# A change to a kernel

A Trainium2 kernel in Tile. Each change is traced through the code before it is run; then its result is given, and at the end why.

## The inputs

From the reference program:

~~~python
D_MODEL = 1024
BATCH = 1
SEQ = 512
DEPTH = 2
DEC_BATCH = 1
DEC_SEQ = 1024
PAST_LEN = 128
N_MIXERS = 2
N_A_LAYERS = (DEPTH + 1) // 2
N_B_LAYERS = DEPTH // 2
A_HEADS = 8
A_Q_LORA = 384
A_KV_LORA = 256
A_NOPE = 128
A_ROPE = 64
A_V = 128
A_WIDTH = A_HEADS * A_V
A_IN = A_Q_LORA + A_KV_LORA + A_ROPE + A_WIDTH
ROPE_THETA = 10000.0
Q_BLOCK = 128
B_WIDTH = 2 * D_MODEL
B_GROUPS = 8
B_GROUP_DIM = B_WIDTH // B_GROUPS
B_CHUNK = 128
B_IN = 3 * B_WIDTH
RMS_EPS = 1e-6
LN_EPS = 1e-5
kernel_name = "hybrid_mla_gmlp_encoder"
_first_inputs = setup_inputs
_narrow_inputs = setup_inputs
~~~

The reference program's inputs, by name, type and shape:

~~~text
x_prompt: float32 [1, 512, 1024]
x_sample: float32 [1, 1024, 1024]
norm_g: float32 [2, 1024]
final_g: float32 [1024]
a_w_in: float32 [1, 1024, 1728]
a_q_norm: float32 [1, 384]
a_kv_norm: float32 [1, 256]
a_w_q_up: float32 [1, 384, 1536]
a_w_kv_up: float32 [1, 256, 2048]
a_w_out: float32 [1, 1024, 1024]
b_w_in: float32 [1, 1024, 6144]
b_ln_g: float32 [1, 2048]
b_ln_b: float32 [1, 2048]
b_w_s: float32 [1, 8, 128, 128]
b_b_s: float32 [1, 8, 128]
b_w_out: float32 [1, 2048, 1024]
~~~

## The kernel

This version passes the check below. Parts that the changes do not touch are left out, as marked.

~~~python
from contextlib import ExitStack
import numpy as np
import concourse.bass as bass
import concourse.tile as tile
from concourse import mybir
from concourse.masks import make_identity
F32 = mybir.dt.float32
F32R = mybir.dt.float32r
AF = mybir.ActivationFunctionType
ALU = mybir.AluOpType
AX = mybir.AxisListType
D = 1024
KD = D // 128
# ... lines 14 to 18 left out
C = 512
V_NG0, V_NG1, V_FG, V_QG, V_KVG, V_LG, V_LB = 0, 8, 16, 24, 27, 29, 45
N_VEC = 61
H = 384
LEFT = ("A11", "A12", "S2", "S1", "S3", "S4", "A22")
BANK = "XYXZXZX"
PV = 28
class Weights:
# ... lines 27 to 32 left out
    def _load(self, i):
# ... lines 34 to 38 left out
        t = self.pool.tile([128, 1024], F32, tag="w_raw", bufs=3, name="w_raw")
# ... lines 40 to 42 left out
    def _split(self, i):
        made = self.made.pop(i, None)
        raw, n = made(*self.raw.pop(i, ())) if made else self.raw.pop(i)
        hi = self.pool.tile([128, 1024], F32R, tag="w_hi", bufs=3, name="w_hi")
        lo = self.pool.tile([128, 1024], F32R, tag="w_lo", bufs=3, name="w_lo")
        self.nc.scalar.copy(hi[:, :n], raw[:, :n])
# ... lines 49 to 69 left out
def trunk_kernel(tc, A):
# ... lines 71 to 74 left out
    def open_pool(name, side="left", **kw):
        es_p = ExitStack()
        p = es_p.enter_context(tc.tile_pool(
            name=name, bufs=1, side=side, reuse_waits="tile", **kw))
        opened[name] = es_p
        return p
    def close_pool(name):
        opened.pop(name).close()
    srcs = {}
    for i in range(14):
        srcs["wa", i] = A["wa"][i]
# ... lines 86 to 90 left out
    for G in range(2):
# ... lines 92 to 100 left out
    def step(fn, *keys):
        prog.append((keys, fn))
    st = {}
    def mm_tile(name="mm"):
        return st["ps"].tile([128, C], F32, tag=st["mm"], bufs=4, name=name)
    def big_tile(name="big"):
        return st["ps"].tile([128, 2 * C], F32, tag="big", bufs=2, name=name)
    def tmp(name="tmp", dtype=F32):
        return st["tp"].tile([128, C], dtype, tag="tmp", bufs=5, name=name)
# ... lines 110 to 115 left out
    def split(hi, lo, src):
        act.copy(hi, src)
# ... lines 118 to 122 left out
    def token_pow(ms, n_feat, eps, n=4):
        dve.tensor_scalar(out=ms[:, :n], in0=ms[:, :n], scalar1=1.0 / n_feat, scalar2=eps,
                          op0=ALU.mult, op1=ALU.add)
        r = st["tp"].tile([128, 4], F32, tag="rstd", bufs=4, name="rstd")
        pool_e.tensor_tensor(out=r[:, :n], in0=ms[:, :n], in1=st["mhalf"][:, :n], op=ALU.pow)
        return r
    def ms_tile():
        return st["tp"].tile([128, 4], F32, tag="ms", bufs=2, name="ms")
    def split_tmp(src):
        t = tmp("sh", F32R), tmp("sl", F32R)
# ... lines 133 to 135 left out
        ps = mm_tile("ps_n")
# ... lines 137 to 139 left out
    def norm_r(parts, n_feat, eps=RMS_EPS):
        ps = ones_mm(parts)
        dg = tmp("dg")
# ... lines 143 to 146 left out
    def norm_d(r):
        dg = tmp("dg")
# ... lines 149 to 152 left out
        ps = mm_tile("ps_st")
# ... lines 154 to 159 left out
        ps = mm_tile("ps_bc")
# ... lines 161 to 164 left out
    def sq_acc(acc, src, first, on_dve=False):
        if first:
            s = acc
        elif st["acc_n"] == 4:
            s = st["ap"].tile([128, C], F32, tag="sq", bufs=2, name="sq")
        else:
            s = tmp("sq")
# ... lines 172 to 177 left out
    def vec(i):
        return st["vec"][:, i:i + 1]
    def new_acc():
        return st["ap"].tile([128, C], F32, tag="acc", bufs=st["acc_n"], name="acc")
    def setup():
        st["W"] = Weights(nc, open_pool("w", side="right"), srcs, order, 1, 3)
        st["ps"], st["mm"] = open_pool("psum", space=bass.MemoryType.PSUM), "mm"
        const = open_pool("const")
        st["tp"] = open_pool("tmp")
        st["dram"] = open_pool("dram", space=bass.MemoryType.DRAM)
        st["ident"] = const.tile([128, 128], F32, name="ident")
        make_identity(nc, st["ident"])
        ones = tmp("ones")
        dve.memset(ones[:, :128], 1.0)
        st["onesr"] = const.tile([128, 128], F32R, name="onesr")
        act.copy(st["onesr"], ones[:, :128])
# ... lines 194 to 198 left out
        st["vec"] = const.tile([128, N_VEC], F32, name="vec")
        nc.sync.dma_start(out=st["vec"], in_=A["vec"])
        st["const"] = const
        act.copy(st["mhalf"], st["mhalf"])
        for g in range(3):
            for k in range(KD):
                st["x1d", g, k] = st["dram"].tile([128, C], F32, name=f"x1_{g}_{k}")
# ... lines 206 to 208 left out
    def ksl(k):
        return slice(k * 128, (k + 1) * 128)
    class AIn:
        def __init__(self, b, n_ch):
            self.b, self.n_ch = b, n_ch
        def open_in(self, side):
            st["ip", self.b] = st["ap"] = open_pool("in" + self.b, side=side)
# ... lines 216 to 218 left out
        def load_split(self, k, c, sq_on_dve=False):
            b, ip = self.b, st["ip", self.b]
            acc = st["acc", b, c]
            x = tmp("x")
            nc.sync.dma_start(out=x, in_=xsrc(b, k, c))
            hi = ip.tile([128, C], F32R, name=f"h_hi{k}_{c}")
            lo = ip.tile([128, C], F32R, name=f"h_lo{k}_{c}")
            act.activation(out=hi, in_=x, func=AF.Copy, scale=vec(V_NG0 + k))
            dve.scalar_tensor_tensor(
                out=lo, in0=x, scalar=vec(V_NG0 + k), in1=hi.bitcast(F32),
# ... lines 229 to 231 left out
        def stats0(self, c):
            st["n0", self.b, c] = split_tmp(st.pop(("acc", self.b, c)))
        def stats1(self, c):
            if self.b == "s":
                st["r0", self.b, c] = rstd_of(st.pop(("acc", self.b, c)), D)
            else:
                r = norm_r(st.pop(("n0", self.b, c)), D)
                st["n1", self.b, c] = norm_d(r)
        def stats2(self, c):
            if self.b == "s":
                bc = bcast_rstd(st.pop(("r0", self.b, c)))
            else:
                bc = ones_mm(st.pop(("n1", self.b, c)))
            t = st["ip", self.b].tile([128, C], F32, name=f"rbc{c}")
            act.copy(t, bc)
            st["rbc", self.b, c] = t
        def mm(self, f, c):
            wh, wl = st["W"].get(("wa", f))
            ps = mm_tile()
            mm3(ps, [(wh[:, ksl(k)], wl[:, ksl(k)], *st["h", self.b, k, c]) for k in range(KD)])
            st["aps", self.b, f, c] = ps
        def evac(self, f, c):
            b, n_ch = self.b, self.n_ch
            ps = st.pop(("aps", b, f, c))
            rbc = st["rbc", b, c]
            cc = slice(c * C, (c + 1) * C)
            if f < 5:
                if c == 0:
                    st["raw", b, f] = st["gp", b].tile(
                        [128, n_ch * C], F32, tag="g", bufs=8, name="raw")
                raw = st["raw", b, f][:, cc]
                dve.tensor_tensor(out=raw, in0=ps, in1=rbc, op=ALU.mult)
# ... lines 264 to 267 left out
            elif f == 5:
                kr = tmp("kr")
                dve.tensor_tensor(out=kr, in0=ps, in1=rbc, op=ALU.mult)
                cos, sin = tmp("cos"), tmp("sin")
                nc.sync.dma_start(out=cos, in_=A["cos"][:, cc])
                nc.sync.dma_start(out=sin, in_=A["sin"][:, cc])
                u = tmp("rope")
# ... lines 275 to 284 left out
            else:
                if c == 0:
                    st["gate", b, f - 6] = st["gp", b].tile(
                        [128, n_ch * C], F32, tag="g", bufs=8, name="gate")
                t = tmp("gt")
                dve.tensor_tensor(out=t, in0=ps, in1=rbc, op=ALU.mult)
                act.activation(out=st["gate", b, f - 6][:, cc], in_=t, func=AF.Silu)
        def lat0(self, kv, c):
            st["l0", self.b, kv, c] = split_tmp(st.pop(("lacc", self.b, bool(kv), c)))
        def lat1(self, kv, c):
            n = 256 if kv else 384
            if self.b == "s":
                st["l1", self.b, kv, c] = rstd_of(st.pop(("lacc", self.b, bool(kv), c)), n)
            else:
                st["l1", self.b, kv, c] = norm_d(norm_r(st.pop(("l0", self.b, kv, c)), n))
        def lat2(self, kv, c):
            b = self.b
            bc = (bcast_rstd if b == "s" else ones_mm)(st.pop(("l1", b, kv, c)))
            cc = slice(c * C, (c + 1) * C)
            for f in (3, 4) if kv else (0, 1, 2):
                raw = st["raw", b, f][:, cc]
                dve.scalar_tensor_tensor(out=raw, in0=raw, scalar=vec(V_QG + f), in1=bc,
# ... lines 307 to 312 left out
    def a_in_s():
        a = AIn("s", 2)
        def begin():
            st["gp", "s"] = open_pool("gates", side="right")
            st["lp", "s"] = open_pool("lats", side="right")
            st["krp", "s"] = open_pool("krs")
            a.open_in("left")
            W = st["W"]
            st["w0"] = [[W.pool.tile([128, 1024], F32R, tag="w_" + x, bufs=3, name="w0" + x)
                         for x in ("hi", "lo")] for _ in range(3)]
# ... lines 323 to 333 left out
        def k_step(k, c):
            def fn():
                if c == 0:
                    raw = st["W"].pool.tile([128, 384], F32, tag="w_raw", bufs=3, name="w0raw")
                    nc.sync.dma_start(out=raw, in_=A["wa0"][k])
                a.load_split(k, c, sq_on_dve=(c == 0))
                if c == 0:
                    for f in range(3):
                        split(st["w0"][f][0][:, ksl(k)], st["w0"][f][1][:, ksl(k)], raw[:, ksl(f)])
                if c == 1 and k == 0:
                    t = [big_tile(), big_tile()]
                    for f in range(3):
                        st["aps", "s", f, 1] = t[f // 2][:, (f % 2) * C:(f % 2 + 1) * C]
                if c == 0 or k < 4:
                    for f in range(3):
                        mm_part(f, c, [k])
                elif k == 7:
                    for f in range(3):
                        mm_part(f, c, range(4, 8))
            return fn
        for k in range(KD):
            step(k_step(k, 0))
        for k in range(KD):
# ... lines 357 to 375 left out
        for f in range(3, 14):
            for c in range(2):
                step(lambda f=f, c=c: a.mm(f, c), ("wa", f))
# ... lines 379 to 382 left out
        step(lambda: close_pool("ins"))
    def a_in_p(first):
        a = AIn("p", 1)
        def begin():
            close_pool("lats")
            a.open_in("right")
        prep = [begin] + [lambda k=k: a.load_split(k, 0) for k in range(KD)]
        prep.append(lambda: a.stats0(0))
        def begin2():
            close_pool("krs")
            st["gp", "p"] = open_pool("gatep")
            st["lp", "p"] = st["krp", "p"] = open_pool("latp")
# ... lines 395 to 403 left out
        steps = []
        for f in range(14):
            if f == 12:
                steps += first
            steps.append((lambda f=f: a.mm(f, 0), ("wa", f)))
            steps += [(e,) for e in extra.get(f, [])]
            if f >= 2:
                steps.append((lambda f=f: a.evac(f, 0),))
        return prep, steps
    def attention(b, n_ch):
# ... lines 414 to 416 left out
        def begin():
            ap = st["at", b] = open_pool("att" + b)
# ... lines 419 to 421 left out
        def p_k(h, c):
            def fn():
                wh, wl = st["W"].get(("wh", h))
                ps = mm_tile()
                cc = slice(c * C, (c + 1) * C)
                mm3(ps, [(wh[:, ksl(3 + k)], wl[:, ksl(3 + k)],
                          st["lat", b, 3 + k][0][:, cc], st["lat", b, 3 + k][1][:, cc])
                         for k in range(2)])
                if c == 0:
                    st["k", h] = [st["at", b].tile([128, T], F32R, tag="k" + x, bufs=2, name="k" + x)
                                  for x in "hl"]
                split(st["k", h][0][:, cc], st["k", h][1][:, cc], ps)
            return fn, ("wh", h)
        def p_q(h, c):
            def fn():
                wh, wl = st["W"].get(("wh", h))
                ps = mm_tile()
                cc = slice(c * C, (c + 1) * C)
                mm3(ps, [(wh[:, ksl(k)], wl[:, ksl(k)],
                          st["lat", b, k][0][:, cc], st["lat", b, k][1][:, cc])
                         for k in range(3)])
                st["q", h, c] = [st["at", b].tile([128, C], F32R, tag="q" + x, bufs=2, name="q" + x)
                                 for x in "hl"]
                split(st["q", h, c][0], st["q", h, c][1], ps)
            return fn, ("wh", h)
        def p_qr(p, c):
            cc = slice(c * C, (c + 1) * C)
            def f1():
# ... lines 450 to 454 left out
                qx, qs = st["qx"], st["qs"] = tmp("qx"), tmp("qs")
                act.copy(qx, ps)
# ... lines 457 to 463 left out
            def f3():
                qr = st["qx"]
                dve.tensor_tensor(out=qr, in0=qr, in1=st["qs"], op=ALU.add)
                for e in range(2):
                    t = st["at", b].tile([128, C], F32R, tag="qr", bufs=2 + n_ch, name="qr")
                    s, o = 64 * e, 64 * (1 - e)
                    act.copy(t[s:s + 64], qr[s:s + 64])
# ... lines 471 to 474 left out
        def p_v(p, i):
            def fn():
                wh, wl = st["W"].get(("wp", p))
                ps = mm_tile()
                for e in range(2):
                    tt = ksl(2 * i + e)
                    mm3(ps[:, e * 256:(e + 1) * 256],
                        [(st["lat", b, 3 + k][0][:, tt], st["lat", b, 3 + k][1][:, tt],
                          wh[:, 384 + k * 256:640 + k * 256], wl[:, 384 + k * 256:640 + k * 256])
                         for k in range(2)])
                t = [st["at", b].tile([128, 2, 256], F32R, tag=f"v{x}{i}", bufs=1, name="v" + x)
                     for x in "hl"]
                split(t[0].rearrange("p a b -> p (a b)"), t[1].rearrange("p a b -> p (a b)"), ps)
                st["v", p, i] = t
            return fn, ("wp", p)
        def scores(i):
# ... lines 491 to 493 left out
            for j2 in range(2):
# ... lines 495 to 497 left out
                cc = slice(kc * C, (kc + 1) * C)
# ... lines 499 to 506 left out
        def softmax1(i):
            s = st["s", i]
            sm = st["at", b].tile([128, 4, ns], F32, tag="sm", bufs=4, name="sm")
# ... lines 510 to 513 left out
            pt = st["at", b].tile([128, ns, T], F32, tag="p", bufs=2, name="p")
# ... lines 515 to 524 left out
        def transp(i):
            pt = st.pop(("p", i))[0].rearrange("p a b -> p (a b)")
            out = []
            for hf in range(2):
                ps = mm_tile("pst")
                for j in range(4):
                    pe.transpose(ps[:, ksl(j)], pt[:, ksl(hf * 4 + j)], st["ident"])
                out.append(ps)
            st["pst", i] = out
        def transp_evac(i):
            for j2, ps in enumerate(st.pop(("pst", i))):
                hf, e = (j2, i % 2) if n_ch == 2 else (0, j2)
                if e == 0:
                    st["pt", hf] = [st["at", b].tile([128, 4, 256], F32R, tag=f"pt{x}{hf}", bufs=1,
                                                     name="pt" + x) for x in "hl"]
                hi, lo = (t[:, :, ksl(e)] for t in st["pt", hf])
                split(hi, lo, ps.rearrange("p (a b) -> p a b", a=4))
        def pv(ci):
# ... lines 543 to 545 left out
            mm3(ps, [(st["v", h // 2, kt // 2][0][:, kt % 2, oh],
                      st["v", h // 2, kt // 2][1][:, kt % 2, oh],
                      st["pt", kt // 4][0][:, kt % 4, :], st["pt", kt // 4][1][:, kt % 4, :])
                     for kt in range(4 * n_ch)])
# ... lines 550 to 588 left out
        def main(weave, filler):
# ... lines 590 to 592 left out
            for i in range(n + 2):
                pc = pieces.get(i, [])
                if i >= n and filler:
                    step(*filler.pop(0))
# ... lines 597 to 625 left out
            step(lambda: close_pool("att" + b))
        return first, main
    class AOut:
        def __init__(self, b, n_ch, g0):
            self.b, self.n_ch, self.g0 = b, n_ch, g0
        def split_go(self, h, c):
            t = [st["go_pool"].tile([128, C], F32R, name=f"go{x}{h}") for x in "hl"]
            cc = slice(c * C, (c + 1) * C)
            split(t[0], t[1], st["gate", self.b, h][:, cc])
            st["go", self.b, h, c] = t
        def out(self, f, c):
            g = self.g0 + c
            x = tmp("x")
# ... lines 639 to 641 left out
            mm3(ps, [(wh[:, ksl(k)], wl[:, ksl(k)], *st["go", self.b, k, c]) for k in range(KD)])
# ... lines 643 to 647 left out
        def stats0(self, c):
            g = self.g0 + c
            st["n1", g] = split_tmp(st.pop(("acc1", g)))
        def stats(self, c):
            g = self.g0 + c
            r = norm_r(st.pop(("n1", g)), D)
            pool_e.tensor_copy(st["r1"][:, 4 * g:4 * g + 4], r)
    def b_setup():
        bp = st["b2"] = open_pool("b2", side="right")
# ... lines 657 to 660 left out
        st["h2a"] = open_pool("h2a", side="right")
        st["hq"] = open_pool("hq", side="right")
    def b_dram():
        dp = st["dram"]
        for vu in range(2):
            st["Sv", vu] = dp.tile([128, 4, 4, C], F32, name=f"sv{vu}")
        for i in range(16):
            st["Su", i] = dp.tile([128, 4, C], F32, name=f"su{i}")
        for k in range(KD):
            st["yd", k] = dp.tile([128, C], F32, name=f"yd{k}")
        for G in range(2):
            st["v2d", G] = dp.tile([128, 6, 2048], F32, name=f"v2d{G}")
            for d in range(16):
                st["sd", G, d] = dp.tile([128, 2 * H], F32, name=f"sd{G}_{d}")
    def b_bias(i):
        def fn():
            rs = mm_tile("rs")
            ones = tmp("ones")[:, :128]
            dve.memset(ones, 1.0)
            pe.matmul(rs, ones, st["wsT"][:, i * 4:(i + 1) * 4, :].rearrange("p a b -> p (a b)"),
                      start=True, stop=True)
            bs = tmp("bs")
            nc.sync.dma_start(out=bs, in_=A["bs"][:, i * C:(i + 1) * C].to_broadcast([128, C]))
            for j in range(8):
                d = 8 * i + j
                o = ksl(j // 2)
                dve.scalar_tensor_tensor(out=st["R"][:, d, :], in0=rs[:, o], scalar=vec(V_LB + d),
                                         in1=bs[:, o], op0=ALU.mult, op1=ALU.add)
        return fn
    def sums(o, x11, x12, x21, x22):
        for r, a, b, op in ((1, x21, x22, ALU.add), (0, o[1], x11, ALU.subtract),
# ... lines 692 to 707 stand in the diff
        vu, j = divmod(2 * n, PV)
        i, kt = divmod(j, 4)
        s, blk = AT[LEFT[i]]
        t = st["Sv", vu] if s else A["wv"][vu]
        return t[:, blk, kt:kt + 2, :].rearrange("p a b -> p (a b)")
    def bv_parts(G, q):
        hi, lo = st["W"].get(("bv", G, q // 2))
        o = slice(q % 2 * C, q % 2 * C + C)
        return hi[:, o], lo[:, o]
    def bu_src(G, n, j):
# ... lines 718 to 724 left out
        def m1(t, _):
            x = st["a", n, 1] = t
            o = [st["ws"].tile([128, 1024], F32, tag="su", bufs=4, name="su") for _ in range(2)]
            p = [t[:, h * C:(h + 1) * C] for t in o for h in range(2)]
            y = st.pop(("a", n, 0))
# ... lines 730 to 736 left out
        if j == 2:
            return None, lambda: (st.pop(("su", n)), 1024)
        return None, lambda: (st.pop(("a", n, 1))[:, C:], C)
# ... lines 740 to 742 left out
    def bu_parts(G, n, i):
        o = slice(PLACE[i][1] * C, PLACE[i][1] * C + C)
        return [t[:, o] for t in st["W"].get(bu_key(G, n, i))]
    def b_prep(G):
        Q = {}
        def load():
            for k in range(4):
                Q[k] = st["hq"].tile([128, 4, H], F32, name=f"hQ{k}")
                for j in range(2):
                    t0, t1 = 2 * H * G, 2 * H * (G + 1)
                    while t0 < t1:
                        g, o = divmod(t0, C)
                        h, q = divmod(t0 - 2 * H * G, H)
                        n = min(C - o, H - q, t1 - t0)
                        nc.sync.dma_start(out=Q[k][:, j + 2 * h, q:q + n],
                                          in_=st["x1d", g, k + 4 * j][:, o:o + n])
                        t0 += n
        def rb0(h):
            def fn():
                dg = tmp("dg")[:, :H]
                r = st["r1"][:, 6 * G + 3 * h:6 * G + 3 * h + 3]
                dve.tensor_tensor(out=dg.rearrange("p (a b) -> p a b", a=3),
                                  in0=st["ident"].unsqueeze(1).to_broadcast([128, 3, 128]),
                                  in1=r.unsqueeze(2).to_broadcast([128, 3, 128]), op=ALU.mult)
                t = tmp("sh", F32R), tmp("sl", F32R)
                split(t[0][:, :H], t[1][:, :H], dg)
                st["n2", h] = t
            return fn
        def rb1(h):
            def fn():
                a, b = st.pop(("n2", h))
                ps = mm_tile("ps_n")
# ... lines 775 to 782 stand in the diff
            hl = [t[:, j * H:(j + n) * H].rearrange("p (a b) -> p a b", a=n) for t in st[dst, k]]
            split(hl[0], hl[1], src)
        def first(k):
            def fn():
                q = Q[k]
# ... lines 788 to 794 stand in the diff
                split_to(k, "ga", 0, q[:, 0:2, :])
            return fn
        def second(k):
            def fn():
                q = Q[k]
                dve.tensor_tensor(out=q[:, 2, :], in0=q[:, 3, :], in1=q[:, 2, :], op=ALU.subtract)
                dve.tensor_tensor(out=q[:, 0, :], in0=q[:, 2, :], in1=q[:, 0, :], op=ALU.add)
                split_to(k, "ga", 2, q[:, 0:1, :])
            return fn
        def third(k):
            def fn():
                q = Q[k]
                x = tmp("t1")[:, :H].unsqueeze(1)
                dve.tensor_tensor(out=x, in0=q[:, 3:4, :], in1=q[:, 0:1, :], op=ALU.subtract)
                split_to(k, "ga", 3, x)
            return fn
        def fourth(k):
            def fn():
                q = Q[k]
                st["gb", k] = [st["h2b"].tile([128, 3 * H], F32R, tag=f"gb{e}{k}", bufs=1, name="gb" + e)
                               for e in "hl"]
                split_to(k, "gb", 0, q[:, 2:4, :])
            return fn
        def fifth(k):
            def fn():
                q = Q[k]
                dve.tensor_tensor(out=q[:, 1, :], in0=q[:, 1, :], in1=q[:, 0, :], op=ALU.subtract)
                split_to(k, "gb", 2, q[:, 1:2, :])
            return fn
        return [load] + [rb0(0), rb0(1), rb1(0), rb1(1)], [
            [f(k) for k in range(4)] for f in (first, second, third, fourth, fifth)]
    def right(i, k, o=slice(0, H)):
        t, j = (st["ga", k], i) if i < 4 else (st["gb", k], i - 4)
        return [a[:, j * H + o.start:j * H + o.stop] for a in t]
    def bank(role):
        return st["ps"].tile([128, C], F32, tag="x" if role == "X" else "y", bufs=4, name=role)
    def chain3(ps, lhs, rhs, first, last):
        (lh, ll), (rh, rl) = lhs, rhs
        pe.matmul(ps, lh, rh, start=first, stop=False, skip_group_check=True)
        pe.matmul(ps, lh, rl, start=False, stop=False, skip_group_check=True)
        pe.matmul(ps, ll, rh, start=False, stop=last, skip_group_check=True)
    def gather(i, ps, keep, new, n, sink):
        X, Y, Z = (ps.get(r) for r in "XYZ")
        def held(src):
            t = new("t")[:, :n]
            act.copy(t, src[:, :n])
# ... lines 841 to 843 left out
        elif i == 1:
            sink(0, 0, keep.pop("t1"), Y[:, :n])
# ... lines 846 to 849 left out
        elif i == 4:
            sink(1, 1, keep.pop("t5"), X[:, :n])
        elif i == 5:
            sink(0, 1, keep.pop("t2"), Z[:, :n])
        else:
            sink(1, 0, None, X[:, :n])
    def b_v(G):
        out = []
        for vu in range(2):
            banks = [{} for _ in range(3)]
            keeps = [{} for _ in range(3)]
            def sink_of(j, vu=vu):
                def sink(fi, th, held, ps):
                    tt, fc = 3 * th + j, 2 * vu + fi
                    if ("bn", tt) not in st:
                        st["bn", tt] = st["pv"].tile([128, 4, 6], F32, tag=f"bn{tt}", bufs=1, name="bn")
                    c = st["pv"].tile([128, C], F32, tag="c", bufs=5, name="c")
# ... lines 867 to 869 left out
                    act.activation(out=c, in_=ps, func=AF.Gelu)
                    dve.bn_stats(out=st["bn", tt][:, fc, :], in_=c)
                    nc.sync.dma_start(out=st["v2d", G][:, tt, fc * C:(fc + 1) * C], in_=c)
                return sink
            def new(_):
                return st["pv"].tile([128, C], F32, tag="t", bufs=4, name="t")
            for i in range(7):
                for k in range(4):
                    q = vu * PV + 4 * i + k
                    def fn(i=i, k=k, q=q, banks=banks, keeps=keeps, sink_of=sink_of, new=new):
                        w = bv_parts(G, q)
                        for j in range(3):
                            if k == 0 and i in (0, 1, 3):
                                banks[j][BANK[i]] = bank(BANK[i])
                            chain3(banks[j][BANK[i]], right(i, k, ksl(j)), w,
                                   k == 0 and i in (0, 1, 3), k == 3)
                        if k == 3:
                            for j in range(3):
                                gather(i, banks[j], keeps[j], new, C, sink_of(j))
                    out.append((fn, ("bv", G, q // 2)))
        def norm():
            mv = st["mv"]
            for tt in range(6):
                dve.bn_aggr(out=mv[:, tt, 0:2], in_=st.pop(("bn", tt)).rearrange("p a b -> p (a b)"))
            dve.tensor_scalar(out=mv[:, :6, 2], in0=mv[:, :6, 1], scalar1=LN_EPS, scalar2=None, op0=ALU.add)
            pool_e.tensor_tensor(out=mv[:, :6, 3], in0=mv[:, :6, 2], in1=st["mhalf"], op=ALU.pow)
        out.append((norm,))
# ... lines 897 to 909 stand in the diff
        def unit(n, func, outs, woven=()):
            banks, keep = {}, {}
            def sink(fi, th, held, ps):
                o = outs[fi]
                part = o[:, th * H:(th + 1) * H]
                if held is not None:
                    dve.tensor_tensor(out=part, in0=ps, in1=held, op=ALU.add)
                    if (fi, th) == (0, 1):
                        act.activation(out=o, in_=o, func=func)
                    elif fi:
                        act.activation(out=part, in_=part, func=func)
                else:
                    act.activation(out=part, in_=ps, func=func)
            for i in range(7):
                def fn(i=i):
                    wh, wl = bu_parts(G, n, i)
                    if i == 0:
                        for _ in range(2):
                            outs.append(st["pu"].tile([128, 2 * H], F32, tag="uo", bufs=6, name="uo"))
                    if i in (0, 1, 3):
                        banks[BANK[i]] = bank(BANK[i])
                    for k in range(4):
                        chain3(banks[BANK[i]][:, :H], (wh[:, ksl(k)], wl[:, ksl(k)]), right(i, k),
                               k == 0 and i in (0, 1, 3), k == 3)
# ... lines 934 to 940 stand in the diff
            def fn():
                d = 2 * p + e
                sv = st.pop("sv0", None) or new_sv()
                for h in range(2):
                    ps = bank("sv")
                    for j in range(3):
                        pe.matmul(ps[:, ksl(j)], st["vin", p][:, 3 * h + j, ksl(e)], st["wsT"][:, p, :],
                                  start=True, stop=True)
                    dve.scalar_tensor_tensor(
                        out=sv[:, h * H:(h + 1) * H].rearrange("p (a b) -> p a b", a=3),
                        in0=ps[:, :H].rearrange("p (a b) -> p a b", a=3),
                        scalar=vec(V_LG + d),
                        in1=st["R"][:, d:d + 1, :].to_broadcast([128, 3, 128]),
                        op0=ALU.mult, op1=ALU.add)
                dve.tensor_tensor(out=u[e], in0=sv, in1=u[e], op=ALU.mult)
            return fn
        def end(p, u, g):
            def fn():
                for e in range(2):
# ... lines 960 to 975 stand in the diff
            x = tmp("s")
            t0 = g * C
            while t0 < (g + 1) * C:
                G, o = divmod(t0, 2 * H)
                n = min(2 * H - o, (g + 1) * C - t0)
                nc.sync.dma_start(out=x[:, t0 - g * C:t0 - g * C + n], in_=st["sd", G, d][:, o:o + n])
                t0 += n
            hl = [st["pre"].tile([128, C], F32R, name=f"s{e}{d}") if d < pre else
                  st["po"].tile([128, C], F32R, tag="s" + e, bufs=24 if g else 15, name="s" + e)
                  for e in "hl"]
            split(hl[0], hl[1], x)
            st["sf", g, d] = hl
        return fn
    def b_out(g, extra, last):
        HC = C // 2
        ys = {}
        def fin0():
            st["f0"] = split_tmp(st.pop(("acc2", g)))
        def fin1():
            st["fr"] = norm_d(norm_r(st.pop("f0"), D))
        def fin2():
            bc = ones_mm(st.pop("fr"))
            if g == 0:
                st["bc0"] = st["hq"].tile([128, C], F32, name="bc0")
                act.copy(st["bc0"], bc)
# ... lines 1001 to 1008 stand in the diff
        def scale_out(bc, o):
            for f in range(KD):
                y = ys[f // 4][:, f % 4, o]
                dve.scalar_tensor_tensor(out=y, in0=y, scalar=vec(V_FG + f), in1=bc,
                                         op0=ALU.mult, op1=ALU.mult)
                nc.sync.dma_start(out=A["y"][f][:, g * C + o.start:g * C + o.stop], in_=y)
        def half_norm(hf, sq):
            ps = mm_tile("ps_st")
            for j in range(2):
                js = ksl(2 * hf + j)
# ... lines 1019 to 1024 left out
        def half_scale(hf):
            r = st.pop("hr")
            ps = mm_tile("ps_bc")
            for j in range(2):
                pe.matmul(ps[:, ksl(j)], r[:, j:j + 1].to_broadcast([128, 128]),
                          st["ident"], start=True, stop=True)
            scale_out(ps[:, :HC], slice(hf * HC, hf * HC + HC))
        def out(f, u, key, o):
            n = o.stop - o.start
# ... lines 1034 to 1039 stand in the diff
            for kk in range(KD):
                k = 8 * u + kk
                sh, sl = (t[:, o] for t in st["sf", g, k])
                pe.matmul(ps, wh[:, ksl(kk)], sh, start=(k == 0), stop=False)
                pe.matmul(ps, wh[:, ksl(kk)], sl, start=False, stop=False)
                pe.matmul(ps, wl[:, ksl(kk)], sh, start=False, stop=(k == 15))
            if u == 1:
                if g == 0:
                    y = tmp("y")
                elif f // 4 not in ys:
                    ys[f // 4] = st["po"].tile([128, 4, C], F32, tag="y", bufs=4, name="y")
# ... lines 1051 to 1055 left out
                if n == C:
                    sq_acc(st["acc2", g], y, f == 0)
                    if g == 0:
                        nc.sync.dma_start(out=st["yd", f], in_=y)
                    return
                sq = tmp("sq")[:, :n]
                act.activation(out=sq, in_=y, func=AF.Square)
                hf = o.start // HC
                if (f, hf) in ((6, 0), (7, 1)):
                    a = st["acc2", g][:, o]
                    pool_e.tensor_tensor(out=a, in0=a, in1=sq, op=ALU.add)
                else:
                    st["hsq"] = sq
        todo = [(f, "wbo", slice(0, C)) for f in range(KD)]
        if last:
# ... lines 1071 to 1077 stand in the diff
                if i == 8:
                    step((lambda: half_norm(0, st["hsq"])) if u == 0 else lambda: half_scale(0))
                for e in extra[:1]:
                    step(e)
                extra = extra[1:]
# ... lines 1083 to 1089 stand in the diff
    a_in_s()
    first_s, main_s = attention("s", 2)
    first_p, main_p = attention("p", 1)
    steps(first_s)
# ... lines 1094 to 1100 stand in the diff
        st["go_pool"] = st["ap"] = open_pool("outs0", side="right")
        st["acc_n"] = 2
    step(open_out0)
    weave = [(2 + i, lambda i=i: out_s.split_go(i, 0)) for i in range(KD)]
    main_p(weave, [(lambda f=f: out_s.out(f, 0), ("wao", f)) for f in range(2)])
    def open_out1():
# ... lines 1107 to 1115 stand in the diff
    for f in range(KD):
# ... lines 1117 to 1125 stand in the diff
                step(lambda: st.update(go_pool=st["op"]))
# ... lines 1127 to 1133 stand in the diff
    def open_prep():
        close_pool("outs0")
        close_pool("gates")
        b_setup()
        st["ap"], st["acc_n"] = st["hq"], 1
    step(open_prep)
    head, kinds = b_prep(0)
    rest = sum(kinds[1:], [])
    woven = [[lambda: out_s.stats(1), head[0]], head[1:3], head[3:5]] + [[f] for f in kinds[0]] + [rest[:2]]
    for f in range(KD):
        step(lambda f=f: out_p.out(f, 0), ("wao", f))
# ... lines 1145 to 1147 left out
    def open_b():
        close_pool("outp")
        close_pool("gatep")
        close_pool("psum")
        st["ps"], st["mm"] = open_pool("psumb", space=bass.MemoryType.PSUM), "y"
    def open_in():
        st["pre"] = open_pool("pre")
        st["h2b"] = open_pool("h2b")
        st["pv"] = open_pool("pv")
    def open_ug(G):
        close_pool("pv")
        st["pu"] = open_pool("pu")
    def open_su(G):
        close_pool("hq")
        if G == 0:
            st["ws"] = open_pool("ws", side="right")
    def open_out(G):
        close_pool("pu")
        close_pool("h2b")
        if G == 0:
            close_pool("ws")
            st["hq"] = open_pool("hq", side="right")
        else:
            close_pool("h2a")
            close_pool("b2")
        st["po"] = open_pool("po")
        st["ap"], st["acc_n"] = st["po"] if G else st["hq"], 1 + G
    def close_out():
# ... lines 1176 to 1182 stand in the diff
            step(*s)
            if rest:
                step(rest.pop(0))
            if i in late:
                step(late[i])
# ... lines 1188 to 1206 stand in the diff
        for k in keys:
            pass
    seq, live = [], []
    inst = {}
    prog2 = []
    for keys, fn in prog:
        ks = []
        for k in keys:
            if k not in live:
                live.append(k)
                if len(live) > 4:
                    live.pop(0)
# ... lines 1219 to 1225 left out
    for keys, fn in prog2:
# ... lines 1227 to 1234 left out
    for name in list(opened)[::-1]:
        close_pool(name)
# ... lines 1237 to 1243 left out
def _layout(I):
# ... lines 1245 to 1249 left out
    A["xs"] = I["x_sample"][0].T.reshape(KD, 128, TS)
    A["xp"] = I["x_prompt"][0].T.reshape(KD, 128, TP)
# ... lines 1252 to 1255 left out
    A["wa"] = np.stack([flat(kp(wi[:, f * 128:(f + 1) * 128])) for f in range(14)])
# ... lines 1257 to 1279 left out
    A["vec"] = np.concatenate([v.reshape(-1, 128).T for v in (
# ... lines 1281 to 1284 left out
def kernel(**inputs):
# ... lines 1286 to 1291 left out
    A["y"] = nc.dram_tensor("y", (KD, 128, TS + TP), F32, kind="ExternalOutput").ap()
# ... lines 1293 to 1297 left out
~~~

## The check

Each version is built for the chip and then run in the instruction-level simulator with its race detector on. The run must end, and the outputs must be finite and agree with the reference within bounds. A version can fail by a data race, a semaphore race, a deadlock, NaN or inf, wrong values, a read of memory that it has not written, or a refusal by the build. The simulator fills memory that was never written with NaN and refuses most reads of bytes that still belong to an earlier tile. Tile gives a tile its slot at its first write; tiles of one tag take their slots in the order in which the code first writes them, while other ready work may be reordered; a deadlock over slots is found when the kernel is built.

## Change 1, to the kernel above

~~~diff
--- before.py
+++ after.py
@@ -692,16 +692,18 @@
                             (2, x11, x21, ALU.subtract), (3, x12, o[0], ALU.subtract)):
             dve.tensor_tensor(out=o[r], in0=a, in1=b, op=op)
     def w_sums(u):
-        def fn():
-            vu, kt, hf = u // 8, u // 2 % 4, u % 2
-            o = slice(hf * 256, hf * 256 + 256)
-            t = st["ws"].tile([128, 4, 256], F32, tag="ws", bufs=2, name="ws")
+        vu, kt, hf = u // 8, u // 2 % 4, u % 2
+        o = slice(hf * 256, hf * 256 + 256)
+        def load():
+            t = st["wsum", u] = st["ws"].tile([128, 4, 256], F32, tag="ws", bufs=3 - vu, name="ws")
             nc.sync.dma_start(out=t, in_=A["wv"][vu][:, :, kt, o])
+        def make():
+            t = st.pop(("wsum", u))
             for r, a, b, op in ((3, 2, 3, ALU.add), (2, 0, 2, ALU.subtract),
                                 (0, 3, 0, ALU.subtract), (1, 1, 0, ALU.subtract)):
                 dve.tensor_tensor(out=t[:, r, :], in0=t[:, a, :], in1=t[:, b, :], op=op)
             nc.sync.dma_start(out=st["Sv", vu][:, :, kt, o], in_=t)
-        return fn
+        return load, make
     AT = {"A11": (0, 0), "A12": (0, 1), "A22": (0, 3),
           "S2": (1, 0), "S4": (1, 1), "S3": (1, 2), "S1": (1, 3)}
     def bv_src(n):
@@ -775,8 +777,8 @@
                 pe.matmul(ps[:, :H], st["onesr"], a[:, :H], start=True, stop=False)
                 pe.matmul(ps[:, :H], st["onesr"], b[:, :H], start=False, stop=True)
                 if h == 0:
-                    st["rbc1"] = st["hq"].tile([128, 2, H], F32, name="rbc")
-                act.copy(st["rbc1"][:, h, :], ps[:, :H])
+                    st["rbc1", G] = st["pre" if G else "hq"].tile([128, 2, H], F32, name="rbc")
+                act.copy(st["rbc1", G][:, h, :], ps[:, :H])
             return fn
         def split_to(k, dst, j, src):
             n = src.shape[1]
@@ -788,7 +790,7 @@
                 for j in range(2):
                     dve.scalar_tensor_tensor(
                         out=q[:, j:j + 3:2, :], in0=q[:, j:j + 3:2, :],
-                        scalar=vec(V_NG1 + k + 4 * j), in1=st["rbc1"],
+                        scalar=vec(V_NG1 + k + 4 * j), in1=st["rbc1", G],
                         op0=ALU.mult, op1=ALU.mult)
                 st["ga", k] = [st["h2a"].tile([128, 4 * H], F32R, tag=f"ga{e}{k}", bufs=1, name="ga" + e)
                                for e in "hl"]
@@ -897,13 +899,14 @@
         return out
     def b_ug(G, early):
         def load_v(p):
+            v = st["vin", p] = st["pu"].tile([128, 6, 256], F32, tag="vin", bufs=2, name="vin")
+            nc.sync.dma_start(out=v, in_=st["v2d", G][:, :, p * 256:(p + 1) * 256])
+        def norm_v(p):
             def fn():
-                v = st["pu"].tile([128, 6, 256], F32, tag="vin", bufs=2, name="vin")
-                nc.sync.dma_start(out=v, in_=st["v2d", G][:, :, p * 256:(p + 1) * 256])
+                v = st["vin", p]
                 for tt in range(6):
                     dve.tensor_scalar(out=v[:, tt, :], in0=v[:, tt, :], scalar1=st["mv"][:, tt, 0:1],
                                       scalar2=st["mv"][:, tt, 3:4], op0=ALU.subtract, op1=ALU.mult)
-                st["vin", p] = v
             return fn
         def new(_):
             return st["pu"].tile([128, H], F32, tag="t", bufs=4, name="t")
@@ -934,7 +937,8 @@
                     gather(i, banks, keep, new, H, sink)
                 step(fn, bu_key(G, n, i))
                 for s in woven[i:i + 1]:
-                    step(s)
+                    if s:
+                        step(s)
         def new_sv():
             return st["pu"].tile([128, 2 * H], F32, tag="sv", bufs=2, name="sv")
         def mix(p, u, e):
@@ -960,16 +964,15 @@
                     dve.tensor_tensor(out=u[e], in0=u[e], in1=g[e], op=ALU.mult)
                     nc.sync.dma_start(out=st["sd", G, 2 * p + e], in_=u[e])
             return fn
-        step(load_v(0))
-        step(lambda: st.update(sv0=new_sv()))
+        step(lambda: (load_v(0), st.update(sv0=new_sv())))
         for p in range(8):
             u, g = [], []
-            unit(2 * p, AF.Gelu, u)
+            unit(2 * p, AF.Gelu, u, ((), (), norm_v(0)) if p == 0 else ())
             if p < 7:
-                step(load_v(p + 1))
+                step(lambda p=p: load_v(p + 1))
             for e in range(2):
                 step(mix(p, u, e))
-            unit(2 * p + 1, AF.Silu, g, early if p == 7 else ())
+            unit(2 * p + 1, AF.Silu, g, early if p == 7 else ((), (), norm_v(p + 1)))
             step(end(p, u, g))
     def s_load(g, d, pre=0):
         def fn():
@@ -1001,8 +1004,10 @@
             else:
                 scale_out(bc, slice(0, C))
         def fin3(f):
-            y = tmp("y")
-            nc.sync.dma_start(out=y, in_=st["yd", f])
+            st["yl", f] = tmp("y")
+            nc.sync.dma_start(out=st["yl", f], in_=st["yd", f])
+        def fin4(f):
+            y = st["yl", f]
             dve.scalar_tensor_tensor(out=y, in0=y, scalar=vec(V_FG + f), in1=st["bc0"],
                                      op0=ALU.mult, op1=ALU.mult)
             nc.sync.dma_start(out=A["y"][f][:, :C], in_=y)
@@ -1034,6 +1039,7 @@
             wh, wl = st["W"].get(key)
             if u == 0:
                 st["ops", f] = mm_tile()
+            else:
                 st["xr", f] = tmp("xr")
                 nc.sync.dma_start(out=st["xr", f][:, :n], in_=st["x1d", g, f][:, o])
             ps = st["ops", f][:, :n]
@@ -1071,7 +1077,7 @@
             lo, hi = slice(0, HC), slice(HC, C)
             todo[6:] = [(6, "wbo", lo), (7, "wbo", lo), (7, "wbo", hi), (6, "wbo2", hi)]
         todo = [(i, *t, u) for i, t in enumerate(todo) for u in range(2)]
-        todo[1], todo[2] = todo[2], todo[1]
+        todo[:6] = todo[0:6:2] + todo[1:6:2]
         for i, f, nm, o, u in todo:
                 key = (nm, f, u)
                 step(lambda a=(f, u, key, o): out(*a), key)
@@ -1083,7 +1089,7 @@
         if last:
             step(lambda: half_norm(1, st["hsq"]))
             step(lambda: half_scale(1))
-        return [fin0, fin1, fin2] + [lambda f=f: fin3(f) for f in range(KD if g == 0 else 0)]
+        return [fin0, fin1, fin2], [[lambda f=f, fn=fn: fn(f) for f in range(KD)] for fn in (fin3, fin4)]
     def steps(lst):
         for s in lst:
             step(*s)
@@ -1094,7 +1100,26 @@
     prep_p, mm_p = a_in_p(first_p)
     weave = [(57 + (0 if i == 0 else min(1 + (i - 1) * 6 // 8, 7)), f) for i, f in enumerate(prep_p)]
     main_s(weave, [mm_p[0], mm_p[2]])
-    steps(mm_p[1:2] + mm_p[3:])
+    def open_sums():
+        if ("v2d", 0) not in st:
+            b_dram()
+        st["ws"] = open_pool("ws", side="right")
+    def sums_at(n, us):
+        if 0 <= n - 2 < len(us):
+            step(w_sums_of[us[n - 2]][1])
+        if 0 <= n < len(us):
+            step(w_sums_of[us[n]][0])
+    w_sums_of = [w_sums(u) for u in range(16)]
+    n = 0
+    for s in mm_p[1:2] + mm_p[3:]:
+        step(*s)
+        if len(s) > 1 and s[1][0] == "wa":
+            if n == 0:
+                step(open_sums)
+            sums_at(n, range(8))
+            if n == 9:
+                step(lambda: close_pool("ws"))
+            n += 1
     out_s, out_p = AOut("s", 2, 0), AOut("p", 1, 2)
     def open_out0():
         close_pool("inp")
@@ -1107,9 +1132,7 @@
         close_pool("latp")
         st["op"] = open_pool("outp")
         st["go_pool"] = open_pool("outs1")
-        st["ws"] = open_pool("ws")
-        b_dram()
-    sums_v = [w_sums(u) for u in range(16)]
+        open_sums()
     step(open_out1)
     for h in range(KD):
         step(lambda h=h: out_s.split_go(h, 1))
@@ -1117,9 +1140,9 @@
         for c in range(2):
             if f > 1 or c:
                 step(lambda f=f, c=c: out_s.out(f, c), ("wao", f))
-                for _ in range(2 if f in (3, 4) and c else 1):
-                    if sums_v:
-                        step(sums_v.pop(0))
+                sums_at(2 * f + c - 3, range(8, 16))
+                if 2 * f + c == 13:
+                    step(lambda: close_pool("ws"))
             if f == 7:
                 step(lambda: out_s.stats0(0)) if c == 0 else step(lambda: out_s.stats(0))
             if f == 2 and c == 0:
@@ -1127,7 +1150,6 @@
             if f > 1 and c or f > 5:
                 step(lambda i=(f - 2 if c else f): out_p.split_go(i, 0))
     def end_out_s():
-        close_pool("ws")
         close_pool("outs1")
     step(end_out_s)
     step(lambda: out_s.stats0(1))
@@ -1176,7 +1198,9 @@
         close_pool("po")
         close_pool("pre")
     step(open_b)
-    late = {1: lambda: out_p.stats0(0), 5: lambda: out_p.stats(0), 33: b_bias(0), 37: b_bias(1)}
+    head, kinds = b_prep(1)
+    late = {1: lambda: out_p.stats0(0), 5: lambda: out_p.stats(0), 33: b_bias(0), 37: b_bias(1),
+            41: lambda: (head[1](), head[2]()), 45: lambda: (head[3](), head[4]())}
     for G in range(2):
         step(open_in)
         for i, s in enumerate(b_v(G)):
@@ -1188,19 +1212,23 @@
             if i == 30:
                 step(lambda G=G: open_su(G))
         step(lambda G=G: open_ug(G))
-        npre = (1, 3)[G]
+        npre = (0, 3)[G]
         b_ug(G, [s_load(G, d, npre) for d in range(npre)])
         step(lambda G=G: open_out(G))
-        for d in range(npre, 16):
+        for d in range(npre, 8):
             step(s_load(G, d, npre))
+        tail = [lambda i=i, G=G: [s_load(G, d)() for d in range(i, i + 4)] for i in (8, 12)]
         if G == 0:
-            head, kinds = b_prep(1)
-            fin = b_out(0, [lambda: (head[0](), head[1](), head[2]())] + head[3:] + sum(kinds[:3], []), False)
+            fin, yio = b_out(0, tail + head[:1] + sum(kinds[:3], []), False)
             rest = sum(kinds[3:], [])
             step(close_out)
             late = {2 + 2 * i: f for i, f in enumerate(fin)}
+            for f in range(KD):
+                late[7 + 2 * f] = yio[0][f]
+                late[12 + 2 * f] = yio[1][f]
         else:
-            fin = b_out(1, [s_load(2, d) for d in range(16)], False)
+            pair = [lambda i=i: [s_load(2, d)() for d in (i, i + 1)] for i in (0, 2)]
+            fin, _ = b_out(1, tail + pair + [s_load(2, d) for d in range(4, 16)], False)
             b_out(2, fin, True)
     order = []
     for keys, _ in prog:
~~~

### Trace

1. Hunks in order.
- `w_sums`: split into `load` and `make`; tag "ws" gets bufs 3 - vu.
- `rbc1`: keyed by G; for G=1 it lives in pool "pre".
- `first`: reads that new key.
- `load_v`/`norm_v`: DMA and normalisation parted, tag "vin".
- `unit`: skips empty woven entries. The p loop weaves `norm_v`.
- `fin3`/`fin4`: load and scale of `yd` parted, a "tmp" slot held between.
- `out`: the "xr" load moves to u=1.
- `todo`: first six entries become three u=0, then three u=1.
- `b_out` return value becomes a pair.
- `open_sums`, `sums_at`: eight sums move into `mm_p`, eight stay in the out loop; "ws" is on the right side.
- `open_out1`, out loop, `end_out_s`: follow that.
- `late`: G=1's `rb0`/`rb1` run at b_v steps 41 and 45.
- Driver: npre is (0, 3), loads of d 8..15 move into `tail`, and `fin3`/`fin4` go into `late`.

2. `w_sums` in `mm_p`. Steps 1 and 3 onward are kept, so 12 of the 14 "wa" steps remain and n runs 0..11. At n=0 the pool opens and unit 0 loads; at n=2 unit 0 is made and unit 2 loads; at n=7 unit 7 loads and at n=9 it is made, then `close_pool("ws")`. Three tiles at most are live against bufs 3. "ws" sits above "inp" on the right and closes before `open_out0` closes "inp". `("v2d", 0) not in st` makes `b_dram` run once.

3. Out loop. `sums_at(2 * f + c - 3, range(8, 16))`: f=1, c=1 gives n=0, unit 8 loads; f=2, c=0 gives 1; f=6, c=0 gives 9, unit 15 is made; f=6, c=1 (value 13) closes "ws". bufs is 2 for vu=1. Three units are touched around each step, but `make` of n-2 is written before `load` of n, so two are live at once. The pool is above "outs0", which closes later in `open_prep`. This holds.

4. `vin`. `load_v(0)` fills tile 0, `norm_v(0)` runs at i=2 of unit 0, and `mix(0)` follows the whole unit. For p=3, `load_v(4)` comes after unit 6, `norm_v(4)` at i=2 of unit 7, and `mix(4)` after unit 8. For p=7 there is no load, and `early` takes the woven place. Tile p-1 had its last reader in `mix(p-1)`, before `load_v(p+1)`, so two slots are enough. `st["mv"]` is written by `norm` in b_v, the last b_v step.

5. `late` 41 and 45 in G=0. `rb0(h)` reads `st["r1"][:, 6:12]`; columns 8..11 come from `out_p.stats(0)` at `late` 5, columns 6..7 from `out_s.stats(1)` in `woven`. "tmp" holds two `sh`, two `sl` and the second `dg`: five of bufs 5; the first `dg` is dead by then. At 45 (q=45, i=4, k=1) tag "y" has three Z banks live until i=5, leaving one slot. `rb1(0)` uses it, `act.copy` frees it, `rb1(1)` uses it. Both only wait on work that precedes them. `head` is not rebound later, so the lambdas see `b_prep(1)`.

6. Does `st["rbc1", 1]` outlive "pre"? It is read in `first(k)`, among the extras of `b_out(0, ...)`; `close_out` follows. The extras count 2 + 1 + 12 = 15 against 16 todo entries, so none is dropped. For `b_out(1, ...)`: 2 + 2 + 12 = 16, which fits.

7. `fin3`/`fin4`. `late` keys: fin at 2, 4, 6; loads at 7, 9, ..., 21; scales at 12, 14, ..., 26. Load f=2 at 11 precedes scale f=0 at 12, so three "tmp" slots of five are held. `bc0` in "hq" is last read at 26, before `open_su` at 30.

8. `out` and `todo`. The list becomes f0u0, f1u0, f2u0, f0u1, f1u1, f2u1, then f3u0, f3u1 onward. Three accumulators in tag "y" are open, within bufs 4. In the last call, fin2's `ones_mm` takes the fourth and frees it after scaling. "xr" is written at u=1, before its use in the same call.

9. Driver, G=0, pool "po". The tiles are chosen by `st["pre"].tile(...) if d < pre else st["po"].tile([128, C], F32R, tag="s" + e, bufs=24 if g else 15, ...)`. That line is context, unchanged. With npre formerly 1, d=0 went to "pre" and 15 tiles (d=1..15) went to the 15 slots. With `npre = (0, 3)[G]`, `d < 0` is never true, so d=0..15 all go to tag "sh" and tag "sl": sixteen tiles in fifteen slots. Does an early release save the sixteenth?

10. Slot release. A tile frees its slot after all its readers. `st["sf", 0, 0]` is read at kk=0 of u=0 for every f, the last being f7u0. First writes on the tag go in code order, d=0..7 before `b_out`, 8..11 after f0u0, 12..15 after f1u0. Tiles 0..14 fill the slots. Tile 15 must wait for a release; tiles 0..7 have their last read in f7u0, tiles 8..14 in f7u1.

11. Who needs tile 15? f0u1, the fourth `out` call: at kk=7, k = 8 * 1 + 7 = 15. So f0u1 waits for `split` into tile 15, which waits for f7u0. Could scheduling run f7u0 first? Its accumulator comes from `mm_tile()`, tag "y", bufs 4. f0, f1, f2 hold three until their u=1 finishes, f3 may take the fourth. f4's first write needs one of these released, and each release needs a u=1 call, which reads k=15. Hence f4u0..f7u0 cannot begin, tile 0 is never released, and tile 15 is never written. The cycle closes on every schedule.

12. Does G=1 share this? npre=3 puts 13 tiles of g=1 in 24 slots; g=2 adds d=0..10 to reach 24, and d=11 waits for f7u0 of g=1, while its own readers are in `b_out(2)`. Nothing in b_out(1)'s matmuls reads it, so no cycle follows.

13. Space. "pre" for G=0 drops two 2048-byte tiles and gains 3072 bytes. The "ws" move cannot be totalled, since other tiles of those stretches are left out; growth is 12 KiB at most.

14. Weighing: the moves of the sums, `vin`, `rbc1`, "xr" and `fin3`/`fin4` all close. The slot count of tag "s" for g=0 does not: 16 live tiles in 15 slots, with the first consumer of the sixteenth standing before the last reader of the first. The expected failure is a deadlock over slots, found when the kernel is built. An unseen space refusal is the lesser possibility.

Verdict before the run: it deadlocks (chance of passing: 3 in 100).

### Result

The version deadlocked.

~~~text
DeadlockException: Deadlock detected!
Tile sh_12121 (needed by I-12123, InstTensorCopy from kernel.py::117) is waiting for a slot of tag 'sh' (without tag= or offset=, a tile's tag is its name) of pool 'po' (bufs=15); all of that tag's slots are held by sh_11969, sh_11975, sh_11981, sh_11987, sh_11993, sh_11999, sh_12005, sh_12011, sh_12048, sh_12054, sh_12060, sh_12066, sh_12103, sh_12109, sh_12115.
Tile w_hi_12229 (needed by I-12231, InstTensorCopy from kernel.py::48) is waiting for a slot of tag 'w_hi' (without tag= or offset=, a tile's tag is its name) of pool 'w' (bufs=3); all of that tag's slots are held by w_hi_12072, w_hi_12127, w_hi_12186.
Tile w_raw_12271 (needed by I-12272, InstDMACopy from kernel.py::41) is waiting for a slot of tag 'w_raw' (without tag= or offset=, a tile's tag is its name) of pool 'w' (bufs=3); all of that tag's slots are held by w_raw_12125, w_raw_12184, w_raw_12227.
If the tiles on a line above must be live at the same time, raise bufs= for their tag or give some of them another tag.
  line 1321, in kernel: with tile.TileContext(nc) as tc:
~~~

## Trying a fix

Steps 9 to 11 found it: sh_12121 is tile d=15, and the 15 named holders are d=0..14 of pool 'po'. The w_hi and w_raw waits follow. A sixteenth slot is needed; restoring npre=1 would instead enlarge "pre" throughout b_v.

~~~diff
--- before.py
+++ after.py
@@ -985,5 +985,5 @@
                 t0 += n
             hl = [st["pre"].tile([128, C], F32R, name=f"s{e}{d}") if d < pre else
-                  st["po"].tile([128, C], F32R, tag="s" + e, bufs=24 if g else 15, name="s" + e)
+                  st["po"].tile([128, C], F32R, tag="s" + e, bufs=24 if g else 16, name="s" + e)
                   for e in "hl"]
             split(hl[0], hl[1], x)
~~~

Sixteen slots hold d=0..15, so f0u1 no longer waits for f7u0. Space in b_out(0) balances: "po" gains 4096 bytes, "pre" goes from 4096 in the passing kernel to 3072, and "hq" loses the 3072 of rbc. For g=1 the five late loads d=11..15 match five slots freed by f7u0. The left-out lines around the moved sums are the remaining risk. Chance of passing: 87 in 100.

The patched version passed the check.

The run confirms that one more slot per tag ends the deadlock, and that the rest of the change builds and passes with it; the patched version was not run on a chip. The patch cures the fault for the check. It adds no order and gives up no part of the change, only 4096 bytes per partition in "po". No other place needs mending. The moves passed together, and no hunk was tested alone. The five late loads d=11..15 named in the try are loads of g=2, written during `b_out(1)`; the slots that f7u0 frees held tiles of g=1.

## Why change 1 failed

The rule is slot reuse: when all slots of its tag are held, a tile waits until an earlier tile of that tag has had its last reader. It comes from Tile's slot allocation at the first write, taken in code order within a tag. Before the change `npre = (1, 3)[G]` protected the line: `d < pre` put d=0 in "pre", which left d=1..15 for fifteen slots.

On a chip. The build stops while the instructions are being ordered, so no program exists and nothing reaches a chip.

The trace in hindsight. The forecast before the run was right. Steps 9 to 11 hold and decided it. Step 11 explains the block by `mm_tile` slots; the message names the weight slots instead, which stop the same work. Step 2's twelve kept "wa" steps rest on lines left out, and step 13 could form no space total. The patched version keeps the moved sums and passed, so the space doubt is settled for it. Step 12's view is borne out too: d=11 of g=2 waits without a cycle.

To carry over. When a change to a count such as `npre` sends one more tile to a tag whose `bufs` was sized for the old split, recount the tiles live at once. Then check whether the last reader of the tile whose slot it needs can run without the extra tile. Written order alone does not decide this, since ready work may be reordered; a cycle needs that reader to wait, directly or through other work, for the extra tile.
